# A change to a kernel

A Trainium2 kernel in raw Bass for eight cores. Each change is traced through the code before it is run; then its result is given, and at the end why.

## The inputs

From the reference program:

~~~python
D_MODEL = 1024
BATCH = 16
SEQ = 2048
DEPTH = 2
N_A_LAYERS = DEPTH // 2
N_B_LAYERS = DEPTH - N_A_LAYERS
CHUNK = 64
EPS = 1e-6
NEG_INF = -1e30
HEADS_A = 16
HEAD_DIM_A = D_MODEL // HEADS_A
LEFT_CHUNKS = 8
BAND = (LEFT_CHUNKS + 1) * CHUNK
MAX_REL = 128
HEADS_B = D_MODEL // 128
NOPE_DIM = 128
ROPE_DIM = 64
V_DIM = 128
Q_LORA = 768
KV_LORA = 256
ROPE_THETA = 10000.0
Q_BLOCK = 128
D_FF = ((8 * D_MODEL // 3 + 127) // 128) * 128
kernel_name = "yoco_chunked_relpos_mla_macaron"
def setup_inputs(seed: int = 0) -> dict:
    key = jax.random.key(seed)
    ks = jax.random.split(key, 24)
    def w(k, shape, fan_in):
        return jax.random.normal(k, shape, jnp.float32) * fan_in ** -0.5
    def gain(k, shape):
        return 1.0 + 0.05 * jax.random.normal(k, shape, jnp.float32)
    return {
        "x": jax.random.normal(ks[0], (BATCH, SEQ, D_MODEL), jnp.float32),
        "ffn1_norm": gain(ks[1], (DEPTH, D_MODEL)),
        "ffn1_w_in": w(ks[2], (DEPTH, D_MODEL, 2 * D_FF), D_MODEL),
        "ffn1_w_out": w(ks[3], (DEPTH, D_FF, D_MODEL), D_FF),
        "mix_norm": gain(ks[4], (DEPTH, D_MODEL)),
        "ffn2_norm": gain(ks[5], (DEPTH, D_MODEL)),
        "ffn2_w_in": w(ks[6], (DEPTH, D_MODEL, 2 * D_FF), D_MODEL),
        "ffn2_w_out": w(ks[7], (DEPTH, D_FF, D_MODEL), D_FF),
        "a_w_qkv": w(ks[8], (N_A_LAYERS, D_MODEL, 3 * HEADS_A * HEAD_DIM_A), D_MODEL),
        "a_rel_bias": 0.5 * jax.random.normal(ks[9], (N_A_LAYERS, HEADS_A, 2 * MAX_REL + 1), jnp.float32),
        "a_w_o": w(ks[10], (N_A_LAYERS, HEADS_A * HEAD_DIM_A, D_MODEL), HEADS_A * HEAD_DIM_A),
        "kv_norm": gain(ks[11], (D_MODEL,)),
        "kv_w_down": w(ks[12], (D_MODEL, KV_LORA + ROPE_DIM), D_MODEL),
        "kv_latent_norm": gain(ks[13], (KV_LORA,)),
        "kv_w_up": w(ks[14], (KV_LORA, HEADS_B * (NOPE_DIM + V_DIM)), KV_LORA),
        "b_w_dq": w(ks[15], (N_B_LAYERS, D_MODEL, Q_LORA), D_MODEL),
        "b_q_norm": gain(ks[16], (N_B_LAYERS, Q_LORA)),
        "b_w_uq": w(ks[17], (N_B_LAYERS, Q_LORA, HEADS_B * (NOPE_DIM + ROPE_DIM)), Q_LORA),
        "b_w_o": w(ks[18], (N_B_LAYERS, HEADS_B * V_DIM, D_MODEL), HEADS_B * V_DIM),
        "final_norm": gain(ks[19], (D_MODEL,)),
    }
~~~

## The kernel

This version passes the check below. Parts that the changes do not touch are left out, as marked.

~~~python
# ... lines 1 to 5 stand in the diff
F32 = mybir.dt.float32
BF16 = mybir.dt.bfloat16
AF = mybir.ActivationFunctionType
ALU = mybir.AluOpType
NCORES = 8
D = 1024
S = 2048
NSEQ = 2
T = NSEQ * S
NSB = T // 512
DFF = 2816
NJ = 22
# ... lines 18 to 23 left out
G_KV = 48
# ... lines 25 to 33 left out
class R:
    __slots__ = ('n', 'lw', 'rd')
    def __init__(self, n=''):
        self.n = n
        self.lw = None
        self.rd = []
class Op:
    __slots__ = ('eng', 'fn', 'deps', 'pos', 'chan', 'cidx', 'inc', 'cnt', 'rdeps')
class Sched:
    def __init__(self):
        self.ops = {e: [] for e in ENGS}
        self.chans = {}
    def add(self, eng, fn, rd=(), wr=(), chan=None):
        op = Op()
        op.eng = eng
        op.fn = fn
# ... lines 50 to 53 left out
        deps = set()
# ... lines 55 to 61 left out
        op.deps = deps
# ... lines 63 to 89 left out
    def emit(self, nc, stack, final_chans):
# ... lines 91 to 98 left out
        for e in ENGS:
# ... lines 100 to 104 left out
            sems[e] = stack.enter_context(nc.semaphore('s_' + e))
        csems = {}
        for ch in self.chans:
            csems[ch] = stack.enter_context(nc.semaphore('c_' + ch))
        ops = self.ops
        chans = self.chans
        def body_for(e):
            def body(eng):
# ... lines 113 to 132 left out
                if e == 'sp':
                    for ch in final_chans:
                        eng.wait_ge(csems[ch], 16 * chans[ch][0])
# ... lines 136 to 142 left out
def _pc(w, c):
    n = w.shape[1]
    return np.ascontiguousarray(w.reshape(c, 128, n).transpose(1, 0, 2)).reshape(128, c * n)
def build_weight_tiles(inp):
    tiles = []
    index = {}
    def put(name, arr):
        index[name] = len(tiles)
        tiles.append(arr)
    ffns = [(inp['ffn1_w_in'][0], inp['ffn1_w_out'][0]), (inp['ffn2_w_in'][0], inp['ffn2_w_out'][0]),
            (inp['ffn1_w_in'][1], inp['ffn1_w_out'][1]), (inp['ffn2_w_in'][1], inp['ffn2_w_out'][1])]
    for f, (w_in, w_out) in enumerate(ffns):
        for j in range(NJ):
            gu = np.concatenate([w_in[:, j * 128:(j + 1) * 128], w_in[:, DFF + j * 128:DFF + (j + 1) * 128]], axis=1)
            put(('f', f, 'in', j), _pc(gu, 8))
        for i in range(8):
            put(('f', f, 'out', i), _pc(w_out[:, i * 128:(i + 1) * 128], NJ))
    wqkv = inp['a_w_qkv'][0]
    for a in range(8):
        qk = np.concatenate([wqkv[:, a * 128:(a + 1) * 128], wqkv[:, 1024 + a * 128:1024 + (a + 1) * 128]], axis=1)
        put(('a', 'qk', a), _pc(qk, 8))
        put(('a', 'v', a), _pc(wqkv[:, 2048 + a * 128:2048 + (a + 1) * 128], 8))
    awo = inp['a_w_o'][0]
    for i in range(8):
        put(('a', 'o', i), _pc(awo[:, i * 128:(i + 1) * 128], 8))
    wd = inp['kv_w_down']
# ... lines 169 to 188 stand in the diff
    blob = np.zeros((len(tiles), 128, WT), np.float32)
    widths = {}
    for name, k in index.items():
        a = tiles[k]
        blob[k, :, :a.shape[1]] = a
        widths[name] = a.shape[1]
    return blob, index, widths
def tile_index():
    index = {}
    widths = {}
    k = 0
    def put(name, w):
        nonlocal k
        index[name] = k
        widths[name] = w
        k += 1
    for f in range(4):
        for j in range(NJ):
            put(('f', f, 'in', j), 2048)
        for i in range(8):
            put(('f', f, 'out', i), 2816)
    for a in range(8):
        put(('a', 'qk', a), 2048)
        put(('a', 'v', a), 1024)
# ... lines 213 to 223 stand in the diff
def build_consts(inp):
    def g8(v):
        return v.reshape(-1, 128).T
    gains = np.zeros((128, NG), np.float32)
    gains[:, 0:8] = g8(inp['ffn1_norm'][0])
    gains[:, 8:16] = g8(inp['ffn1_norm'][1])
    gains[:, 16:24] = g8(inp['mix_norm'][0])
    gains[:, 24:32] = g8(inp['mix_norm'][1])
    gains[:, 32:40] = g8(inp['ffn2_norm'][0])
    gains[:, 40:48] = g8(inp['ffn2_norm'][1])
    gains[:, 48:56] = g8(inp['kv_norm'])
    gains[:, 56:64] = g8(inp['final_norm'])
    gains[:, 64:66] = g8(inp['kv_latent_norm'])
    gains[:, 66:72] = g8(inp['b_q_norm'][0])
    tab = inp['a_rel_bias'][0]
    cvec = np.ascontiguousarray(np.broadcast_to(tab[:, 256][None, :], (128, 16))).astype(np.float32)
    j = np.arange(128)[:, None, None]
    dl = np.arange(2)[None, :, None]
    i = np.arange(128)[None, None, :]
    idx = np.clip(128 * dl + i - j, -128, 128) + 128
    bias = tab[:, idx]
    bias = bias.reshape(8, 2, 128, 2, 128).transpose(0, 2, 1, 3, 4)
    bias = np.ascontiguousarray(bias).reshape(8, 128, 512).astype(np.float32)
    half = 32
    freqs = (10000.0 ** (-np.arange(half, dtype=np.float32) / half)).astype(np.float32)
# ... lines 249 to 256 stand in the diff
    windex, wwidth, ntiles = tile_index()
    xT = nc.dram_tensor("xT", [D, T], F32, kind="ExternalInput").ap()
    wblob = nc.dram_tensor("wblob", [ntiles, 128, WT], F32, kind="ExternalInput").ap()
# ... lines 260 to 267 stand in the diff
    sch = Sched()
    stack = ExitStack()
# ... lines 270 to 277 stand in the diff
        wbf = [(sb_alloc("wbf%d" % i, [128, WT], BF16), R()) for i in range(4)]
        rstd = [(sb_alloc("rstd%d" % i, [128, 512], F32), R()) for i in range(2)]
        sg = [(sb_alloc("sg%d" % i, [128, 512], F32), R()) for i in range(2)]
        gains = sb_alloc("gains_sb", [128, NG], F32)
        gR = R()
        cvec = sb_alloc("cvec_sb", [128, 16], F32)
        cvR = R()
        ones = sb_alloc("ones_sb", [128, 128], BF16)
        onesR = R()
# ... lines 287 to 293 stand in the diff
        ones32 = sb_alloc("ones32_sb", [128, 128], F32)
        ones32R = R()
        sch.add('pool', lambda e: e.memset(ones32[:], 1.0), wr=[ones32R])
        ident = sb_alloc("ident_sb", [128, 128], BF16)
        identR = R()
        sch.add('pool', lambda e: e.dma_start(out=ident[:], in_=ident_d), wr=[identR], chan='ident')
        epsc = sb_alloc("eps_sb", [128, 8], F32)
        epsR = R()
        sch.add('pool', lambda e: e.memset(epsc[:], EPS), wr=[epsR])
        cnt = {}
        def nxt(name, n):
            v = cnt.get(name, 0)
            cnt[name] = v + 1
            return v % n
        arena_rs = []
        fence_ops = []
        def new_stage():
# ... lines 311 to 317 left out
            for d in ops:
                k = ('c', d.chan) if d.chan is not None else d.eng
                key = d.cidx if d.chan is not None else d.pos
                if k not in best or key > best[k][0]:
                    best[k] = (key, d)
            for d in fence_ops:
                k = ('c', d.chan) if d.chan is not None else d.eng
                key = d.cidx if d.chan is not None else d.pos
                if k not in best or key > best[k][0]:
                    best[k] = (key, d)
            del fence_ops[:]
            fence_ops.extend(v[1] for v in best.values())
            cur16[0] = 0
            cur32[0] = 0
        cur16 = [0]
        cur32 = [0]
        def AR(name=''):
            r = R(name)
# ... lines 336 to 341 stand in the diff
            assert cur16[0] <= A16N, cur16[0]
            return arena16[:, o:o + n]
        def a32(n):
            o = cur32[0]
# ... lines 346 to 353 stand in the diff
                sch.add('act', lambda e: e.activation(out, out, AF.Exp, scale=-1.0), wr, wr)
            else:
                sch.add('dve', lambda e: e.reciprocal(out, in_), rd, wr)
        def dma(out, in_, rd, wr, chan):
            return sch.add('sp', lambda e: e.dma_start(out=out, in_=in_), rd, wr, chan)
        steps = []
        def step(tiles, fn):
            steps.append((tiles, fn))
        def issue_tile(name, k):
# ... lines 363 to 365 left out
            wb, wbR = wbf[bi]
            src = wblob[windex[name], :, 0:w]
# ... lines 368 to 381 left out
        def xview(x, i, sb):
            return x[i * 128:(i + 1) * 128, sb * 512:(sb + 1) * 512]
        def norm_core(x3, xR, C, gcol, out3, outR, n, sq, defer=None):
# ... lines 385 to 392 left out
            ps, psR = P[7]
# ... lines 394 to 396 left out
            rs, rsR = rstd[k]
# ... lines 398 to 414 left out
        def load_norm(src, srcR, sb, gcol, out3, outR, sq):
            k = nxt('xn', 2)
            xs, xR = xn[k]
            x3 = xs[:].rearrange('p (c t) -> p c t', c=8)
            dma(x3, src.rearrange('(c p) t -> p c t', p=128)[:, :, sb * 512:(sb + 1) * 512],
                list(srcR[sb]), [xR], 'xn%d' % k)
            norm_core(x3, xR, 8, gcol, out3, outR, float(D), sq)
        def resid(po, poR, src, srcR, dst, dstR, i, sb, scale):
            k = nxt('rr', 3)
            r, rR = rr[k]
# ... lines 425 to 428 left out
        def ffn_stage(f, src, srcR, dst, dstR, gcol, final):
# ... lines 430 to 440 left out
            def norm_fn(b):
                def fn(_w):
                    for s in range(NSF):
                        load_norm(src, srcR, b * NSF + s, gcol, st['hn'][:, :, s * 512:(s + 1) * 512],
                                  st['hnR'][s], st['sq'])
                return fn
            def up_fn(b, j):
                def fn(w):
                    wb, wR = w[0]
                    w3 = wb[:, 0:2048].rearrange('p (c n) -> p c n', c=8)
                    hn = st['hn']
                    for s in range(NSF):
                        k = nxt('gu', 2)
                        pg, pgR = P[2 * k]
                        pu, puR = P[2 * k + 1]
                        for c in range(8):
                            MM(pg[:], w3[:, c, 0:128], hn[:, c, s * 512:(s + 1) * 512], c == 0, c == 7,
                               [wR, st['hnR'][s]], [pgR])
                        for c in range(8):
                            MM(pu[:], w3[:, c, 128:256], hn[:, c, s * 512:(s + 1) * 512], c == 0, c == 7,
                               [wR, st['hnR'][s]], [puR])
                        sgt, sgR = sg[k]
                        sch.add('act', lambda e, sgt=sgt, pg=pg: e.activation(sgt[:], pg[:], AF.Silu), [pgR], [sgR])
                        av = st['act'][:, j, s * 512:(s + 1) * 512]
                        sch.add('dve', lambda e, av=av, sgt=sgt, pu=pu: e.tensor_tensor(av, sgt[:], pu[:], ALU.mult),
                                [sgR, puR], [st['actR'][s]])
                return fn
            def down_fn(b, i):
                def fn(w):
                    wb, wR = w[0]
                    w3 = wb[:, 0:2816].rearrange('p (j n) -> p j n', j=NJ)
                    for s in range(NSF):
                        sb = b * NSF + s
                        k = nxt('ob', 3)
                        po, poR = P[4 + k]
                        for j in range(NJ):
                            MM(po[:], w3[:, j, :], st['act'][:, j, s * 512:(s + 1) * 512], j == 0, j == NJ - 1,
                               [wR, st['actR'][s]], [poR])
                        resid(po[:], poR, src, srcR, dst, dstR, i, sb, 0.5)
                        for _ in range(2):
                            if pend:
                                pend.pop(0)()
                    if i == 7:
                        while pend:
                            pend.pop(0)()
# ... lines 486 to 514 left out
                def fn(_w):
                    for s_ in ss:
                        sb = b * NSF + s_
                        k = nxt('xn', 2)
                        xs, xR = xn[k]
                        x3 = xs[:].rearrange('p (c t) -> p c t', c=8)
                        dma(x3, src.rearrange('(c p) t -> p c t', p=128)[:, :, sb * 512:(sb + 1) * 512],
                            list(srcR[sb]), [xR], 'xn%d' % k)
                        slots[(b, s_)] = k
                return fn
            def nm_fn(b, s_):
                def fn(_w):
                    xs, xR = xn[slots[(b, s_)]]
                    x3 = xs[:].rearrange('p (c t) -> p c t', c=8)
                    norm_core(x3, xR, 8, gcol, st['hn'][:, :, s_ * 512:(s_ + 1) * 512], st['hnR'][s_],
                              float(D), st['sq'], pend if b > 0 else None)
# ... lines 531 to 596 left out
        def a_stage(seq, src, srcR, dst, dstR):
# ... lines 598 to 657 left out
            def prologue_fn(w):
                for g in proj_groups(0, w):
                    g()
            step([('a', 'qk', 0), ('a', 'v', 0)], prologue_fn)
            def pair_fn(a):
                def fn(w):
# ... lines 664 to 673 left out
                    units = []
# ... lines 675 to 682 left out
                    def scores(u):
                        QB, hh, r, first, last = units[u]
                        kt = 4 * QB - 4 + r
                        c0, c1 = rng(r)
                        kb = u % 3
                        sp_, spR = SB3[kb]
                        pT, pTR = st['pT'][kb]
# ... lines 690 to 715 left out
                    def pv_(u):
                        QB, hh, r, first, last = units[u]
                        kt = 4 * QB - 4 + r
                        c0, c1 = rng(r)
                        pl = slice(hh * 64, hh * 64 + 64)
                        kb = u % 3
                        pT, pTR = st['pT'][kb]
                        ob = (2 * QB + hh) % 2
                        po, poR = P[2] if ob == 0 else P[6]
                        pd, pdR = P[7] if ob == 0 else P[0]
                        MM(po[:, c0:c1], v3[:, kt, :], pT[:, c0:c1], first, last, [vR, pTR], [poR])
                        MM(pd[:, c0:c1], ones[:], pT[:, c0:c1], first, last, [onesR, pTR], [pdR])
                        if last:
                            rk = nxt('rstd', 2)
                            rd_, rdR = rstd[rk]
                            RCP(rd_[pl, :], pd[pl, :], [pdR], [rdR], 'dve' if hh == 0 else 'act')
                            ao = st['ao']
# ... lines 733 to 736 left out
                    scores(1)
                    gi = 0
                    for u in range(len(units)):
                        if u + 2 < len(units):
                            scores(u + 2)
                        pv_(u)
                        want = (len(nxt_groups) * (u + 1)) // len(units)
                        while gi < want:
                            nxt_groups[gi]()
                            gi += 1
                return fn
            for a in range(8):
# ... lines 749 to 754 stand in the diff
            scale = float(192 ** -0.5)
# ... lines 756 to 778 stand in the diff
                st['cqR'] = [AR() for _ in range(4)]
# ... lines 780 to 831 stand in the diff
                    load_norm(src, srcR, t0 + sbl, G_MIX[1], st['ao'][:, :, sbl * 512:(sbl + 1) * 512],
                              st['aoR'][sbl], st['sq'])
            step([], qnorm_fn)
            def dq_fn(w):
                hn = st['ao']
                for sbl in range(4):
                    cs = slice(sbl * 512, (sbl + 1) * 512)
                    xk = nxt('xn', 2)
                    xs, xR = xn[xk]
                    x3 = xs[:].rearrange('p (c t) -> p c t', c=8)
# ... lines 842 to 947 stand in the diff
        stages = []
        stages.append(lambda dst, dR: ffn_stage(0, xT, xR_in, dst, dR, G_FFN1[0], False))
        stages.append(lambda dst, dR: [a_stage(q, xs_d[0], xsR[0], dst, dR) for q in range(NSEQ)])
        stages.append(lambda dst, dR: ffn_stage(1, xs_d[1], xsR[1], dst, dR, G_FFN2[0], False))
        stages.append(lambda dst, dR: ffn_stage(2, xs_d[2], xsR[2], dst, dR, G_FFN1[1], False))
        stages.append(lambda dst, dR: [b_stage(q, xs_d[2], xsR[2], xs_d[3], xsR[3], dst, dR) for q in range(NSEQ)])
        stages.append(lambda dst, dR: ffn_stage(3, xs_d[4], xsR[4], xs_d[5], xsR[5], G_FFN2[1], True))
        nst = min(upto, len(stages))
        for k in range(nst):
            if k == nst - 1:
                stages[k](outT, outR)
# ... lines 959 to 962 left out
        for tiles, fn in steps:
            first_tile.append(len(tile_seq))
            tile_seq.extend(tiles)
        issued = {}
        nissued = 0
        for m, (tiles, fn) in enumerate(steps):
            a = first_tile[m]
            lim = min(len(tile_seq), a + 4)
            while nissued < lim:
# ... lines 972 to 978 stand in the diff
        stats['maxchan'] = max(v[0] for v in sch.chans.values())
        stats['nsem'] = len(sch.chans) + 5
    return nc, stats
def make_in_maps(inputs):
    inp = {k: np.asarray(v, dtype=np.float32) for k, v in inputs.items()}
    blob, index, widths = build_weight_tiles(inp)
    i2, w2, nt = tile_index()
    assert i2 == index and w2 == widths and nt == blob.shape[0]
    gains, cvec, bias, cosT, sinT = build_consts(inp)
    x = inp['x']
# ... lines 989 to 994 left out
def kernel(**inputs):
    in_maps = make_in_maps(inputs)
    nc, _ = build_program()
# ... lines 998 to 1002 left out
    return np.concatenate(outs, axis=0).astype(np.float32)
~~~

## The check

Each version is built for the chip and then run in the instruction-level simulator with its race detector on. The run must end, and the outputs must be finite and agree with the reference within bounds. A version can fail by a data race, a semaphore race, a deadlock, NaN or inf, wrong values, a read of memory that it has not written, or a refusal by the build. The simulator fills memory that was never written with NaN and refuses most reads of bytes that still belong to an earlier tile.

## Change 1, to the kernel above

~~~diff
--- before.py
+++ after.py
@@ -1,5 +1,6 @@
 import numpy as np
 from contextlib import ExitStack
+from functools import partial
 import concourse.bass as bass
 import concourse.mybir as mybir
 from concourse.bass_utils import run_bass_kernel_spmd
@@ -169,20 +170,20 @@
     put(('b', 'dckv'), _pc(wd[:, 0:256], 8))
     perm = np.concatenate([np.arange(32, 64), np.arange(0, 32)])
     rope = wd[:, 256:320]
-    put(('b', 'drope'), _pc(np.concatenate([rope, rope[:, perm]], axis=1), 8))
+    put(('b', 'drope'), _pc(np.concatenate([rope, rope, rope[:, perm], rope[:, perm]], axis=1), 8))
     wdq = inp['b_w_dq'][0]
     for m in range(3):
         put(('b', 'dq', m), _pc(wdq[:, m * 256:(m + 1) * 256], 8))
-    wup = inp['kv_w_up']
-    wuq = inp['b_w_uq'][0]
-    for h in range(8):
-        wk = _pc(wup[:, h * 256:h * 256 + 128], 2)
-        wv = _pc(wup[:, h * 256 + 128:h * 256 + 256], 2)
-        wqn = _pc(wuq[:, h * 192:h * 192 + 128], 6)
-        qr = wuq[:, h * 192 + 128:h * 192 + 192]
-        wqr = _pc(qr, 6)
-        wqs = _pc(qr[:, perm], 6)
-        put(('b', 'head', h), np.concatenate([wk, wv, wqn, wqr, wqs], axis=1))
+    wup = inp['kv_w_up'].reshape(256, 8, 2, 128)
+    wuq = inp['b_w_uq'][0].reshape(768, 8, 192)
+    for h in range(0, 8, 2):
+        wk = _pc(wup[:, h:h + 2, 0].reshape(256, 256), 2)
+        wv = _pc(wup[:, h:h + 2, 1].reshape(256, 256), 2)
+        qr = wuq[:, h:h + 2, 128:192]
+        wqr = _pc(qr.reshape(768, 128), 6)
+        wqs = _pc(qr[:, :, perm].reshape(768, 128), 6)
+        put(('b', 'kvr', h // 2), np.concatenate([wk, wv, wqr, wqs], axis=1))
+        put(('b', 'qn', h // 2), _pc(wuq[:, h:h + 2, 0:128].reshape(768, 256), 6))
     bwo = inp['b_w_o'][0]
     for i in range(8):
         put(('b', 'o', i), _pc(bwo[:, i * 128:(i + 1) * 128], 8))
@@ -213,11 +214,12 @@
     for i in range(8):
         put(('a', 'o', i), 1024)
     put(('b', 'dckv'), 2048)
-    put(('b', 'drope'), 1024)
+    put(('b', 'drope'), 2048)
     for m in range(3):
         put(('b', 'dq', m), 2048)
-    for h in range(8):
-        put(('b', 'head', h), 2048)
+    for h in range(4):
+        put(('b', 'kvr', h), 2560)
+        put(('b', 'qn', h), 1536)
     for i in range(8):
         put(('b', 'o', i), 1024)
     return index, widths, k
@@ -249,8 +251,8 @@
     ang = np.arange(S, dtype=np.float32)[:, None] * freqs[None, :]
     cos = np.cos(ang).astype(np.float32).T
     sin = np.sin(ang).astype(np.float32).T
-    cosT = np.ascontiguousarray(np.concatenate([cos, cos], axis=0))
-    sinT = np.ascontiguousarray(np.concatenate([-sin, sin], axis=0))
+    cosT = np.ascontiguousarray(np.concatenate([cos, cos, cos, cos], axis=0))
+    sinT = np.ascontiguousarray(np.concatenate([-sin, sin, -sin, sin], axis=0))
     return gains, cvec, bias, cosT, sinT
 def build_program(upto=99):
     nc = bass.Bass("TRN2", target_bir_lowering=False)
@@ -260,8 +262,8 @@
     gains_d = nc.dram_tensor("gains", [128, NG], F32, kind="ExternalInput").ap()
     cvec_d = nc.dram_tensor("cvec", [128, 16], F32, kind="ExternalInput").ap()
     bias_d = nc.dram_tensor("biasA", [8, 128, 512], F32, kind="ExternalInput").ap()
-    cos_d = nc.dram_tensor("cosT", [64, S], F32, kind="ExternalInput").ap()
-    sin_d = nc.dram_tensor("sinT", [64, S], F32, kind="ExternalInput").ap()
+    cos_d = nc.dram_tensor("cosT", [128, S], F32, kind="ExternalInput").ap()
+    sin_d = nc.dram_tensor("sinT", [128, S], F32, kind="ExternalInput").ap()
     ident_d = nc.dram_tensor("ident", [128, 128], F32, kind="ExternalInput").ap()
     outT = nc.dram_tensor("outT", [D, T], F32, kind="ExternalOutput").ap()
     xs_d = [nc.dram_tensor("xs%d" % i, [D, T], F32, kind="Internal").ap() for i in range(6)]
@@ -270,8 +272,6 @@
     with stack:
         def sb_alloc(name, shape, dt):
             return stack.enter_context(nc.sbuf_tensor(name, shape, dt))
-        def ps_alloc(name):
-            return stack.enter_context(nc.psum_tensor(name, [128, 512], F32))
         xn = [(sb_alloc("xn%d" % i, [128, 8 * 512], F32), R()) for i in range(2)]
         rr = [(sb_alloc("rr%d" % i, [128, 512], F32), R()) for i in range(3)]
         stg = [(sb_alloc("stg%d" % i, [128, WT], F32), R()) for i in range(3)] if CAST != 'dma' else None
@@ -287,7 +287,11 @@
         A16N = 66560 if CAST == 'dma' else 48128
         arena16 = sb_alloc("arena16", [128, A16N], BF16)
         arena32 = sb_alloc("arena32", [128, 2048], F32)
-        P = [(ps_alloc("ps%d" % i), R()) for i in range(8)]
+        psum = stack.enter_context(nc.psum_tensor("ps", [128, 4096], F32))
+        P = [(psum[:, i * 512:(i + 1) * 512], R()) for i in range(8)]
+        def bank_pair(i):
+            return psum[:, i * 512:(i + 2) * 512].rearrange('p (h t) -> p h t', h=2), [P[i][1], P[i + 1][1]]
+        rcs = [(stack.enter_context(nc.sbuf_tensor("rc%d" % i, [128, 8], F32)), R()) for i in range(2)]
         sch.add('sp', lambda e: e.dma_start(out=gains[:], in_=gains_d), wr=[gR], chan='gains')
         sch.add('sp', lambda e: e.dma_start(out=cvec[:], in_=cvec_d), wr=[cvR], chan='cvec')
         sch.add('pool', lambda e: e.memset(ones[:], 1.0), wr=[onesR])
@@ -336,6 +340,13 @@
             r.rd = list(fence_ops)
             arena_rs.append(r)
             return r
+        def AR_over(olds):
+            r = AR()
+            for o in olds:
+                if o.lw is not None:
+                    r.rd.append(o.lw)
+                r.rd.extend(o.rd)
+            return r
         def a16(n):
             o = cur16[0]
             cur16[0] += n
@@ -346,8 +357,15 @@
             cur32[0] += n
             assert cur32[0] <= 2048
             return arena32[:, o:o + n]
-        def MM(out, lhsT, rhs, start, stop, rd, wr):
-            sch.add('pe', lambda e: e.matmul(out, lhsT, rhs, start=start, stop=stop), rd, wr)
+        def MM(out, lhsT, rhs, start, stop, rd, wr, skip=False):
+            sch.add('pe', lambda e: e.matmul(out, lhsT, rhs, start=start, stop=stop, skip_group_check=skip), rd, wr)
+        last_fill = [None]
+        def fill(ap, value, rd, wr):
+            op = sch.add('pool', lambda e: e.memset(ap, value), rd, wr)
+            key = (ap.start_partition(), ap.partition_size())
+            if last_fill[0] is not None and last_fill[0][0] != key:
+                op.deps.add(last_fill[0][1])
+            last_fill[0] = (key, op)
         def RCP(out, in_, rd, wr, mode=None):
             if (mode or RECIP) == 'act':
                 sch.add('act', lambda e: e.activation(out, in_, AF.Ln), rd, wr)
@@ -749,6 +767,53 @@
                 step([('a', 'qk', a + 1), ('a', 'v', a + 1)] if a + 1 < 8 else [], pair_fn(a))
             for i in range(8):
                 step([('a', 'o', i)], wo_fn(st, i, src, srcR, dst, dstR, t0))
+        def wo_steps(st, wkey, src, srcR, dst, dstR, t0):
+            slots = [xn[k // 8][0][:, (k % 8) * 512:(k % 8 + 1) * 512] for k in range(16)]
+            order = [(i, sbl) for i in range(8) for sbl in range(4)]
+            ws = {}
+            def begin():
+                ws['R'] = [R() for _ in range(16)]
+                for k in range(16):
+                    xR = xn[k // 8][1]
+                    ws['R'][k].lw = xR.lw
+                    ws['R'][k].rd = list(xR.rd)
+                for n in range(16):
+                    load(n)
+            def load(n):
+                if n < len(order):
+                    i, sbl = order[n]
+                    k = n % 16
+                    dma(slots[k], xview(src, i, t0 + sbl), [srcR[t0 + sbl][i]], [ws['R'][k]], 'wl%d' % k)
+            def out_fn(i):
+                def fn(w):
+                    wb, wR = w[0]
+                    w3 = wb[:, 0:1024].rearrange('p (a n) -> p a n', a=8)
+                    ao = st['ao']
+                    for sbl in range(4):
+                        n = i * 4 + sbl
+                        k = n % 16
+                        po, poR = P[nxt('wob', 8)]
+                        for a in range(8):
+                            MM(po[:], w3[:, a, :], ao[:, a, sbl * 512:(sbl + 1) * 512], a == 0, a == 7,
+                               [wR, st['aoR'][sbl]], [poR])
+                        r, rR = slots[k], ws['R'][k]
+                        sch.add('dve', lambda e, r=r, po=po: e.tensor_tensor(r, po[:], r, ALU.add), [poR, rR], [rR])
+                        dma(xview(dst, i, t0 + sbl), r, [rR], [dstR[t0 + sbl][i]], 'ws%d' % k)
+                        if n >= 8:
+                            load(n + 8)
+                    if i == 7:
+                        for k in range(16):
+                            xR = xn[k // 8][1]
+                            if k % 8 == 0:
+                                xR.lw = None
+                                xR.rd = []
+                            if ws['R'][k].lw is not None:
+                                xR.rd.append(ws['R'][k].lw)
+                            xR.rd.extend(ws['R'][k].rd)
+                return fn
+            for i in range(8):
+                step([wkey + (i,)], out_fn(i))
+            return begin
         def b_stage(seq, kvsrc, kvsrcR, src, srcR, dst, dstR):
             st = {}
             t0 = seq * 4
@@ -756,23 +821,20 @@
             def load_tab(sbl):
                 tk = nxt('tab', 2)
                 tb, tbR = st['tab'][tk]
-                dma(tb[0:64, 0:512], cos_d[:, sbl * 512:(sbl + 1) * 512], [], [tbR], 'tab%d' % tk)
-                dma(tb[0:64, 512:1024], sin_d[:, sbl * 512:(sbl + 1) * 512], [], [tbR], 'tab%d' % tk)
+                dma(tb[:, 0:512], cos_d[:, sbl * 512:(sbl + 1) * 512], [], [tbR], 'tab%d' % tk)
+                dma(tb[:, 512:1024], sin_d[:, sbl * 512:(sbl + 1) * 512], [], [tbR], 'tab%d' % tk)
                 return tb, tbR
-            def rope_out(pr, prR, psw, pswR, tb, tbR, out_ap, outR):
-                if nxt('ropet', 2) == 0:
-                    (t1, t1R), (t2, t2R) = sg[0], sg[1]
-                else:
-                    (t1, t1R), (t2, t2R) = rstd[0], rstd[1]
-                sch.add('dve', lambda e: e.tensor_tensor(t1[0:64, :], pr[0:64, :], tb[0:64, 0:512], ALU.mult),
-                        [prR, tbR], [t1R])
-                sch.add('dve', lambda e: e.tensor_tensor(t2[0:64, :], psw[0:64, :], tb[0:64, 512:1024], ALU.mult),
-                        [pswR, tbR], [t2R])
-                sch.add('dve', lambda e: e.tensor_tensor(out_ap, t1[0:64, :], t2[0:64, :], ALU.add),
-                        [t1R, t2R], [outR])
+            def rope_part(part, p, pR, tb, tbR):
+                t, tR = (sg, rstd)[part][st['rope'] % 2]
+                sch.add('dve', lambda e: e.tensor_tensor(t[:], p[:], tb[:, part * 512:(part + 1) * 512], ALU.mult),
+                        [pR, tbR], [tR])
+            def rope_sum(out_ap, outR):
+                (t1, t1R), (t2, t2R) = sg[st['rope'] % 2], rstd[st['rope'] % 2]
+                st['rope'] += 1
+                sch.add('dve', lambda e: e.tensor_tensor(out_ap, t1[:], t2[:], ALU.add), [t1R, t2R], [outR])
             def setup(_w):
                 new_stage()
-                st['sq'] = [(a16(4096).rearrange('p (c t) -> p c t', c=8), AR()) for _ in range(2)]
+                st['rope'] = 0
                 st['ao'] = a16(8 * S).rearrange('p (c t) -> p c t', c=8)
                 st['aoR'] = [AR() for _ in range(4)]
                 st['cq'] = a16(6 * S).rearrange('p (c t) -> p c t', c=6)
@@ -780,52 +842,49 @@
                 st['ckv'] = a16(2 * S).rearrange('p (c t) -> p c t', c=2)
                 st['ckvR'] = [AR() for _ in range(4)]
                 st['kr'] = (a16(S), AR())
-                st['kn'] = (a16(S), AR())
-                st['vh'] = (a16(S).rearrange('p (t n) -> p t n', n=128), AR())
-                st['qn'] = (a16(S), AR())
-                st['qr'] = (a16(S), AR())
-                st['pT'] = [(a16(512), AR()) for _ in range(3)]
-                for nm in ('kr', 'qr'):
-                    buf, bR = st[nm]
-                    sch.add('pool', (lambda buf: lambda e: e.memset(buf[64:128, :], 0.0))(buf), [], [bR])
+                st['osb'] = [(a16(1024).rearrange('p (i d) -> p i d', i=8), AR()) for _ in range(2)]
+                st['base'] = cur16[0]
+                st['sq'] = [(a16(4096).rearrange('p (c t) -> p c t', c=8), AR()) for _ in range(2)]
+                st['hkv'] = a16(8 * S).rearrange('p (c t) -> p c t', c=8)
+                st['hkvR'] = [AR() for _ in range(4)]
                 st['tab'] = [(a32(1024), AR()) for _ in range(2)]
                 for sbl in range(4):
-                    load_norm(kvsrc, kvsrcR, t0 + sbl, G_KV, st['ao'][:, :, sbl * 512:(sbl + 1) * 512],
-                              st['aoR'][sbl], st['sq'])
+                    load_norm(kvsrc, kvsrcR, t0 + sbl, G_KV, st['hkv'][:, :, sbl * 512:(sbl + 1) * 512],
+                              st['hkvR'][sbl], st['sq'])
             step([], setup)
             def ckv_fn(w):
                 wb, wR = w[0]
                 w3 = wb[:, 0:2048].rearrange('p (c n) -> p c n', c=8)
-                hn = st['ao']
+                hn = st['hkv']
                 for sbl in range(4):
                     cs = slice(sbl * 512, (sbl + 1) * 512)
                     xk = nxt('xn', 2)
                     xs, xR = xn[xk]
                     x3 = xs[:].rearrange('p (c t) -> p c t', c=8)
                     for m in range(2):
-                        k = nxt('pj', 2)
-                        pp, ppR = P[k]
+                        pp, ppR = P[nxt('pj', 2)]
                         for c in range(8):
                             MM(pp[:], w3[:, c, m * 128:(m + 1) * 128], hn[:, c, cs], c == 0, c == 7,
-                               [wR, st['aoR'][sbl]], [ppR])
-                        sch.add('dve', lambda e, pp=pp, m=m, x3=x3: e.tensor_copy(x3[:, m, :], pp[:]), [ppR], [xR])
+                               [wR, st['hkvR'][sbl]], [ppR])
+                        sch.add('act', lambda e, pp=pp, m=m, x3=x3: e.activation(x3[:, m, :], pp[:], AF.Copy),
+                                [ppR], [xR])
                     norm_core(x3[:, 0:2, :], xR, 2, G_LAT, st['ckv'][:, :, cs], st['ckvR'][sbl], 256.0, st['sq'])
             step([('b', 'dckv')], ckv_fn)
             def krope_fn(w):
                 wb, wR = w[0]
-                w3 = wb[:, 0:1024].rearrange('p (c n) -> p c n', c=8)
-                hn = st['ao']
+                w3 = wb[:, 0:2048].rearrange('p (c n) -> p c n', c=8)
+                hn = st['hkv']
                 kr, krR = st['kr']
                 for sbl in range(4):
                     cs = slice(sbl * 512, (sbl + 1) * 512)
                     tb, tbR = load_tab(sbl)
-                    pr, prR = P[2]
-                    psw, pswR = P[3]
-                    for c in range(8):
-                        MM(pr[0:64, :], w3[:, c, 0:64], hn[:, c, cs], c == 0, c == 7, [wR, st['aoR'][sbl]], [prR])
-                    for c in range(8):
-                        MM(psw[0:64, :], w3[:, c, 64:128], hn[:, c, cs], c == 0, c == 7, [wR, st['aoR'][sbl]], [pswR])
-                    rope_out(pr, prR, psw, pswR, tb, tbR, kr[0:64, cs], krR)
+                    for part in range(2):
+                        pp, ppR = P[2 + part]
+                        for c in range(8):
+                            MM(pp[:], w3[:, c, part * 128:(part + 1) * 128], hn[:, c, cs], c == 0, c == 7,
+                               [wR, st['hkvR'][sbl]], [ppR])
+                        rope_part(part, pp, ppR, tb, tbR)
+                    rope_sum(kr[:, cs], krR)
             step([('b', 'drope')], krope_fn)
             def qnorm_fn(_w):
                 for sbl in range(4):
@@ -842,106 +901,174 @@
                     for m in range(6):
                         wb, wR = w[m // 2]
                         w3 = wb[:, 0:2048].rearrange('p (c n) -> p c n', c=8)
-                        k = nxt('pj', 2)
-                        pp, ppR = P[k]
+                        pp, ppR = P[nxt('pj', 2)]
                         for c in range(8):
                             MM(pp[:], w3[:, c, (m % 2) * 128:(m % 2 + 1) * 128], hn[:, c, cs], c == 0, c == 7,
                                [wR, st['aoR'][sbl]], [ppR])
-                        sch.add('dve', lambda e, pp=pp, m=m, x3=x3: e.tensor_copy(x3[:, m, :], pp[:]), [ppR], [xR])
+                        sch.add('act', lambda e, pp=pp, m=m, x3=x3: e.activation(x3[:, m, :], pp[:], AF.Copy),
+                                [ppR], [xR])
                     norm_core(x3[:, 0:6, :], xR, 6, G_QN, st['cq'][:, :, cs], st['cqR'][sbl], 768.0, st['sq'])
             step([('b', 'dq', 0), ('b', 'dq', 1), ('b', 'dq', 2)], dq_fn)
-            def head_fn(h):
+            def proj_groups(hp, w, banks):
+                (wa, waR), (wn, wnR) = w
+                wk = wa[:, 0:512].rearrange('p (c n) -> p c n', c=2)
+                wv = wa[:, 512:1024].rearrange('p (c n) -> p c n', c=2)
+                wr = wa[:, 1024:2560].rearrange('p (s c n) -> p s c n', s=2, c=6)
+                wq = wn[:, 0:1536].rearrange('p (c n) -> p c n', c=6)
+                ckv, cq = st['ckv'], st['cq']
+                (kn, knR), (vv, vvR), (qn, qnR), (qr, qrR) = st['heads'][hp % 2]
+                groups = []
+                def bank():
+                    return P[banks[nxt('bpj', 4) % len(banks)]]
+                for sbl in range(4):
+                    cs = slice(sbl * 512, (sbl + 1) * 512)
+                    cR = st['ckvR'][sbl]
+                    qR_ = st['cqR'][sbl]
+                    def g_k(hh, cs=cs, cR=cR):
+                        pp, ppR = bank()
+                        for c in range(2):
+                            MM(pp[:], wk[:, c, hh * 128:(hh + 1) * 128], ckv[:, c, cs], c == 0, c == 1, [waR, cR], [ppR])
+                        sch.add('dve', lambda e: e.tensor_copy(kn[:, hh, cs], pp[:]), [ppR], [knR])
+                    def g_v(half, sbl=sbl, cR=cR):
+                        pp, ppR = bank()
+                        kt = sbl * 4 + half * 2
+                        for t in range(2):
+                            tok = slice((kt + t) * 128, (kt + t + 1) * 128)
+                            for c in range(2):
+                                MM(pp[:, t * 256:(t + 1) * 256], ckv[:, c, tok], wv[:, c, :], c == 0, c == 1,
+                                   [waR, cR], [ppR])
+                        sch.add('dve', lambda e: e.tensor_copy(
+                            vv[:, kt:kt + 2, :, 0:128], pp[:].rearrange('p (t h n) -> p t h n', t=2, h=2)),
+                            [ppR], [vvR])
+                    def g_q(hh, cs=cs, qR_=qR_):
+                        pp, ppR = bank()
+                        for c in range(6):
+                            MM(pp[:], wq[:, c, hh * 128:(hh + 1) * 128], cq[:, c, cs], c == 0, c == 5, [wnR, qR_], [ppR])
+                        sch.add('dve', lambda e: e.tensor_copy(qn[:, hh, cs], pp[:]), [ppR], [qnR])
+                    def g_r(part, cs=cs, qR_=qR_, sbl=sbl):
+                        if part == 0:
+                            st['tb'] = load_tab(sbl)
+                        pp, ppR = bank()
+                        for c in range(6):
+                            MM(pp[:], wr[:, part, c, :], cq[:, c, cs], c == 0, c == 5, [waR, qR_], [ppR])
+                        rope_part(part, pp, ppR, *st['tb'])
+                        if part == 1:
+                            rope_sum(qr[:, cs], qrR)
+                    groups += [partial(g_k, 0), partial(g_k, 1), partial(g_v, 0), partial(g_v, 1),
+                               partial(g_q, 0), partial(g_q, 1), partial(g_r, 0), partial(g_r, 1)]
+                return groups
+            def prologue_fn(w):
+                olds = st['hkvR'] + [r for _, r in st['sq']]
+                cur16[0] = st['base']
+                st['heads'] = []
+                for _ in range(2):
+                    kn = (a16(2 * S).rearrange('p (h t) -> p h t', h=2), AR_over(olds))
+                    vv = (a16(16 * 2 * 130).rearrange('p (t h n) -> p t h n', h=2, n=130), AR_over(olds))
+                    qn = (a16(2 * S).rearrange('p (h t) -> p h t', h=2), AR_over(olds))
+                    qr = (a16(S), AR_over(olds))
+                    st['heads'].append((kn, vv, qn, qr))
+                    fill(vv[0][:, :, :, 128:130], 1.0, [], [vv[1]])
+                for g in proj_groups(0, w, [4, 5, 6, 7]):
+                    g()
+            step([('b', 'kvr', 0), ('b', 'qn', 0)], prologue_fn)
+            items = []
+            for hp in range(4):
+                for Q in range(4):
+                    for kt in range(4 * Q + 4):
+                        items.append(('u', hp, Q, kt))
+            n = 0
+            while n < len(items):
+                if items[n][0] == 'u' and items[n][3] == 4 * items[n][2] + 3:
+                    while len(items) < n + 4:
+                        items.append(('x', 3, 3, 0))
+                    items.insert(n + 4, ('t', items[n][1], items[n][2], 0))
+                n += 1
+            pT = [(rr[k][0][:].bitcast(BF16).rearrange('p (h t) -> p h t', h=2), rr[k][1]) for k in range(3)]
+            def pre(n):
+                if n >= len(items):
+                    return
+                kind, hp, Q, kt = items[n]
+                if kind == 'x':
+                    return
+                s2, sRs = bank_pair(2 * (n % 2))
+                if kind == 't':
+                    osb, osR = st['osb'][(4 * hp + Q) % 2]
+                    for i in range(8):
+                        MM(s2[:, i // 4, (i % 4) * 128:(i % 4 + 1) * 128], osb[:, i, :], ident[:], True, True,
+                           [osR, identR], [sRs[i // 4]])
+                    ao = st['ao']
+                    sch.add('act', lambda e: e.activation(
+                        ao[:, 2 * hp:2 * hp + 2, Q * 512:(Q + 1) * 512], s2[:, :, :], AF.Copy), sRs, [st['aoR'][Q]])
+                    return
+                (kn, knR), _, (qn, qnR), (qr, qrR) = st['heads'][hp % 2]
+                kr, krR = st['kr']
+                c0 = max(kt - 4 * Q, 0) * 128
+                qs = slice(Q * 512 + c0, (Q + 1) * 512)
+                ks = slice(kt * 128, (kt + 1) * 128)
+                for hh in range(2):
+                    MM(s2[:, hh, c0:512], kn[:, hh, ks], qn[:, hh, qs], True, False, [knR, qnR], [sRs[hh]])
+                for hh in range(2):
+                    pl = slice(hh * 64, hh * 64 + 64)
+                    MM(s2[:, hh, c0:512], kr[pl, ks], qr[pl, qs], False, True, [krR, qrR], [sRs[hh]])
+                p2, pR = pT[n % 3]
+                sch.add('act', lambda e: e.activation(p2[:, :, c0:512], s2[:, :, c0:512], AF.Exp, scale=scale),
+                        sRs, [pR])
+                if kt >= 4 * Q:
+                    fill(p2[64:128, :, c0:c0 + 64], 0.0, [], [pR])
+            def post(n):
+                kind, hp, Q, kt = items[n]
+                if kind != 'u':
+                    return
+                _, (vv, vvR), _, _ = st['heads'][hp % 2]
+                p2, pR = pT[n % 3]
+                j0 = max(kt - 4 * Q, 0)
+                for hh in range(2):
+                    for j in range(j0, 4):
+                        i = hh * 4 + j
+                        po, poR = P[4 + i // 3]
+                        k = (i % 3) * 129
+                        MM(po[:, k:k + 129], p2[:, hh, j * 128:(j + 1) * 128], vv[:, kt, hh, 0:129],
+                           kt == 0 and i % 3 == 0, kt == 4 * Q + j, [vvR, pR], [poR], True)
+                if kt == 4 * Q + 3:
+                    osb, osR = st['osb'][(4 * hp + Q) % 2]
+                    rc, rcR = rcs[(4 * hp + Q) % 2]
+                    for b in range(3):
+                        po, poR = P[4 + b]
+                        m = min(8 - 3 * b, 3)
+                        p3 = po[:, 0:m * 129].rearrange('p (i c) -> p i c', c=129)
+                        r3 = rc[:, 3 * b:3 * b + m].unsqueeze(2)
+                        sch.add('dve', lambda e, p3=p3, r3=r3: e.reciprocal(r3, p3[:, :, 128:129]), [poR], [rcR])
+                        sch.add('dve', lambda e, p3=p3, r3=r3, b=b, m=m: e.tensor_tensor(
+                            osb[:, 3 * b:3 * b + m, :], p3[:, :, 0:128], r3.to_broadcast([128, m, 128]), ALU.mult),
+                            [poR, rcR], [osR])
+            wo_begin = []
+            def pair_fn(hp):
                 def fn(w):
-                    wb, wR = w[0]
-                    wk = wb[:, 0:256].rearrange('p (c n) -> p c n', c=2)
-                    wv = wb[:, 256:512].rearrange('p (c n) -> p c n', c=2)
-                    wqn = wb[:, 512:1280].rearrange('p (c n) -> p c n', c=6)
-                    wqr = wb[:, 1280:1664].rearrange('p (c n) -> p c n', c=6)
-                    wqs = wb[:, 1664:2048].rearrange('p (c n) -> p c n', c=6)
-                    ckv = st['ckv']
-                    cq = st['cq']
-                    kn, knR = st['kn']
-                    vh, vhR = st['vh']
-                    qn, qnR = st['qn']
-                    qr, qrR = st['qr']
-                    kr, krR = st['kr']
-                    for sbl in range(4):
-                        cs = slice(sbl * 512, (sbl + 1) * 512)
-                        cR = st['ckvR'][sbl]
-                        qR_ = st['cqR'][sbl]
-                        k = nxt('pj', 2)
-                        pp, ppR = P[k]
-                        for c in range(2):
-                            MM(pp[:], wk[:, c, :], ckv[:, c, cs], c == 0, c == 1, [wR, cR], [ppR])
-                        sch.add('act', lambda e, pp=pp, cs=cs: e.activation(kn[:, cs], pp[:], AF.Copy), [ppR], [knR])
-                        k = nxt('pj', 2)
-                        pp, ppR = P[k]
-                        for tt in range(4):
-                            tok = slice(sbl * 512 + tt * 128, sbl * 512 + (tt + 1) * 128)
-                            for c in range(2):
-                                MM(pp[:, tt * 128:(tt + 1) * 128], ckv[:, c, tok], wv[:, c, :], c == 0, c == 1,
-                                   [wR, cR], [ppR])
-                        sch.add('act', lambda e, pp=pp, sbl=sbl: e.activation(
-                            vh[:, sbl * 4:(sbl + 1) * 4, :], pp[:].rearrange('p (t n) -> p t n', n=128), AF.Copy),
-                            [ppR], [vhR])
-                        k = nxt('pj', 2)
-                        pp, ppR = P[k]
-                        for c in range(6):
-                            MM(pp[:], wqn[:, c, :], cq[:, c, cs], c == 0, c == 5, [wR, qR_], [ppR])
-                        sch.add('act', lambda e, pp=pp, cs=cs: e.activation(qn[:, cs], pp[:], AF.Copy), [ppR], [qnR])
-                        tb, tbR = load_tab(sbl)
-                        pr, prR = P[2] if sbl % 2 == 0 else P[6]
-                        psw, pswR = P[3] if sbl % 2 == 0 else P[7]
-                        for c in range(6):
-                            MM(pr[0:64, :], wqr[:, c, :], cq[:, c, cs], c == 0, c == 5, [wR, qR_], [prR])
-                        for c in range(6):
-                            MM(psw[0:64, :], wqs[:, c, :], cq[:, c, cs], c == 0, c == 5, [wR, qR_], [pswR])
-                        rope_out(pr, prR, psw, pswR, tb, tbR, qr[0:64, cs], qrR)
-                    units = [(Q, kt) for Q in range(4) for kt in range(4 * Q + 4)]
-                    def scores(u):
-                        Q, kt = units[u]
-                        c0 = max(kt - 4 * Q, 0) * 128
-                        kb = u % 3
-                        sp_, spR = (P[4], P[5], P[0])[kb]
-                        qs = slice(Q * 512 + c0, (Q + 1) * 512)
-                        MM(sp_[:, c0:512], kn[:, kt * 128:(kt + 1) * 128], qn[:, qs], True, False,
-                           [knR, qnR], [spR])
-                        MM(sp_[:, c0:512], kr[:, kt * 128:(kt + 1) * 128], qr[:, qs], False, True,
-                           [krR, qrR], [spR])
-                        pT, pTR = st['pT'][kb]
-                        sch.add('act', lambda e: e.activation(pT[:, c0:512], sp_[:, c0:512], AF.Exp, scale=scale),
-                                [spR], [pTR])
-                        if kt >= 4 * Q:
-                            sch.add('pool', lambda e: e.memset(pT[64:128, c0:c0 + 64], 0.0), [], [pTR])
-                    def pv_(u):
-                        Q, kt = units[u]
-                        c0 = max(kt - 4 * Q, 0) * 128
-                        kb = u % 3
-                        pT, pTR = st['pT'][kb]
-                        nkt = 4 * Q + 4
-                        po, poR = P[6] if Q % 2 == 0 else P[2]
-                        pd, pdR = P[7] if Q % 2 == 0 else P[3]
-                        MM(po[:, c0:512], vh[:, kt, :], pT[:, c0:512], kt == 0, kt == nkt - 1, [vhR, pTR], [poR])
-                        MM(pd[:, c0:512], ones[:], pT[:, c0:512], kt == 0, kt == nkt - 1, [onesR, pTR], [pdR])
-                        if kt == nkt - 1:
-                            rk = nxt('rstd', 2)
-                            rd_, rdR = rstd[rk]
-                            RCP(rd_[:], pd[:], [pdR], [rdR])
-                            ao = st['ao']
-                            sch.add('dve', lambda e: e.tensor_tensor(
-                                ao[:, h, Q * 512:(Q + 1) * 512], po[:], rd_[:], ALU.mult),
-                                [poR, rdR], [st['aoR'][Q]])
-                    scores(0)
-                    scores(1)
-                    for u in range(len(units)):
-                        if u + 2 < len(units):
-                            scores(u + 2)
-                        pv_(u)
+                    groups = proj_groups(hp + 1, w, [7]) if hp + 1 < 4 else []
+                    mine = [n for n in range(len(items)) if items[n][1] == hp and items[n][0] == 'u']
+                    nexts = [n for n in range(len(items)) if items[n][1] == hp + 1 and items[n][0] == 'u']
+                    lo = mine[0] if hp else 0
+                    hi = nexts[0] if nexts else len(items)
+                    if hp == 0:
+                        pre(0)
+                        pre(1)
+                    if hp == 3:
+                        wo_begin[0]()
+                    gi = 0
+                    for n in range(lo, hi):
+                        if n == hi - 2:
+                            while gi < len(groups):
+                                groups[gi]()
+                                gi += 1
+                        pre(n + 2)
+                        if gi < len(groups):
+                            groups[gi]()
+                            gi += 1
+                        post(n)
                 return fn
-            for h in range(8):
-                step([('b', 'head', h)], head_fn(h))
-            for i in range(8):
-                step([('b', 'o', i)], wo_fn(st, i, src, srcR, dst, dstR, t0))
+            for hp in range(4):
+                step([('b', 'kvr', hp + 1), ('b', 'qn', hp + 1)] if hp + 1 < 4 else [], pair_fn(hp))
+            wo_begin.append(wo_steps(st, ('b', 'o'), src, srcR, dst, dstR, t0))
         xR_in = dram_rs()
         xsR = [dram_rs() for _ in range(6)]
         outR = dram_rs()
@@ -972,7 +1099,7 @@
                 issued[nissued] = issue_tile(tile_seq[nissued], nissued)
                 nissued += 1
             fn([issued[a + k] for k in range(len(tiles))])
-        final_chans = [ch for ch in sch.chans if ch.startswith('rs') or ch.startswith('fo') or ch.startswith('xs')]
+        final_chans = [ch for ch in sch.chans if ch.startswith(('rs', 'fo', 'xs', 'ws'))]
         sch.emit(nc, stack, final_chans)
         stats = {e: len(sch.ops[e]) for e in ENGS}
         stats['maxcnt'] = {e: max([op.cnt for op in sch.ops[e]] + [0]) for e in ENGS}
~~~

### Trace

1. The diff in order.
- Imports: adds `partial`.
- Weights: `drope` widens to 2048; eight `head` tiles become four `kvr` (2560) and four `qn` (1536).
- `cosT`/`sinT` grow from 64 to 128 rows.
- PSUM becomes one [128, 4096] tensor sliced into `P`, with `bank_pair`; `rcs` adds two [128, 8] tiles.
- New helpers: `AR_over`, the `skip` argument of `MM`, `fill`.
- `wo_steps`: xn cut into 16 slots, channels `wl*` and `ws*`.
- `b_stage`: 128-row rope, `hkv`, head pairs overlaid from `st['base']`, `items` pipeline, pT in `rr`, P[4..6] with three outputs per bank, transposes through `ident`.
- `final_chans` gains `ws`.

2. Weight layout. `wk` is `_pc` of [256, 256] with c=2, 512 columns; `wv` the same; `wqr` and `wqs` are 6*128 = 768 each. 512+512+768+768 = 2560, matching the declared width and `wa[:, 1024:2560]` read as s=2, c=6, n=128. `qn` is 6*256 = 1536. Both index builders emit kvr then qn per pair. Since 2816-wide tiles already fit a slot, 2560 does too. `drope` columns are rope, rope, swapped, swapped; part 0 meets cos and part 1 meets [-sin, sin, -sin, sin], so both 64-row halves of `kr` hold the old rotation. For `qr`, the halves are the two heads.

3. Space. Old arena use: 8192+16384+12288+4096+5*2048+1536 = 52736, above 48128, so the passing code has CAST 'dma' and A16N 66560. New base: 16384+12288+4096+2048+2048 = 36864. With sq and hkv: 36864+8192+16384 = 61440. After the overlay: each head pair takes 4096+4160+4096+2048 = 14400, two give 28800, total 65664. Both fit.
SBUF bytes per partition, with WT 2816: wbf 22528, xn 32768, rr 6144, rstd and sg 8192, arenas 133120+8192, small constants 1440 (gains at 80 columns), rcs 64: total 212448. The Trainium skill gives about 208 KiB usable, 212992 bytes. It fits, with a few hundred bytes over. PSUM is 16 KiB exactly.

4. Does the overlay write over live hkv or sq? `AR_over(olds)` copies each old `lw` and `rd` into the new region's `rd`. It runs in `prologue_fn`, after ckv, krope, qnorm and dq have registered their accesses; no later `norm_core` in this stage uses sq. The new regions also enter `arena_rs` through `AR()`, so the next `new_stage` fences them. Closed.

5. Item list. There are 160 units and 16 't' items. First: index 3 is kt 3 of Q 0, so 't' goes to index 7. Across pairs: after the last unit n of a pair come Q0 kt 0..2 of the next, then 't' at n+4. Last: unit index 174, 'x' at 175..177, 't' at 178, length 179. Index 178 is traced by `pre(n + 2)` at n=176, inside hi=179. A 't' for unit n is traced at loop index n+2, after `post(n)` wrote `osb`. No item is missed.

6. Slots. `pre(n + 2)` uses pT[(n+2)%3], last read in `post(n-1)`, already traced. Score banks are 2*(n%2) and the next one; the previous ACT read there was traced by `pre(n)`. Both carry R objects, including rr's own, so earlier residual DMAs on rr are ordered too. On diagonal units, `fill` writes `p2[64:128, :, c0:c0+64]` after Exp, and `post` starts at j0, so unwritten columns below c0 are not read.

7. Next-pair projections: 32 groups, one per trip, flushed at n == hi-2 before `pre(hi)`, the first reader of the new pair. Pair 0 has about 43 trips. They use only P[7], while outputs are in P[4..6] and scores in P[0..3]. They write `heads[(hp+1)%2]`, whose readers were traced in pair hp-1. The late-called closures bind sbl, cs and region by default arguments. Closed.

8. Three accumulation groups in one bank. At kt=0, j runs 0..3: i=0 has start in P[4], and i=1, 2 do not; i=3 starts P[5]; i=6 starts P[6]. The Trainium skill's PSUM page permits start only on the first matmul of the bank, later groups finding clear bits and overwriting, provided the columns are disjoint. Columns 0, 129, 258 wide 129 are disjoint and end at 387. Later kt never starts. Stop falls at kt = 4Q+j, the true last key tile. The next Q's start waits on DVE's reads through poR. In `g_v` and 't', each short group ends before the next start, so cleared bits harm nothing.

9. Row tiles. Rope matmuls have K=64 at partitions 0 and 64. Could the two row tiles run together in one bank? They write `s2[:, 0]` and `s2[:, 1]`, distinct banks; neighbouring full-K matmuls occupy both row groups. The PSUM page's collision condition does not arise.

10. New reads. Column 128 of `vv` is filled with 1.0 before `g_v`, which writes only 0:128 after it by vvR. All 128 rows of `kr`, `qr` and the table are written. `osb` receives 3+3+2 entries. `rc` entries are written before use; DVE takes one PSUM input and one SBUF broadcast, legal. The two-bank ACT reads are supported on trn2. `fill` touches only SBUF, so Pool is legal. Whether `bitcast`, `unsqueeze`, `to_broadcast`, `start_partition` and `skip_group_check` exist cannot be seen.

11. `wo_steps`. `begin` loads n=0..15 at pair 3, after dq's last xn use, with xn's lw and rd copied to each slot. At n=8, `load(16)` takes slot 0, whose store n=0 is already traced; n=23 loads 31; later calls stop at `n < len(order)`. Each add precedes its store. On channel ws0, store 16 follows load 16, which waits for store 0, so counts on one channel do not overlap; wl0 likewise. At i=7 all slot accesses merge back into xR, so sequence 1's `load_norm` waits. Final waits cover `ws`. Thirty-two more semaphores stay modest beside the 256 on the core, of which some are reserved, though hidden channel names cannot be listed.

12. Deadlock: every dependency points backward in tracing order and each queue follows it, including Pool's weight loads before fills. Weight lookahead of four reuses slots a-2 and a-1, last read in the previous step. `fill`'s added edge also points backward. No cycle.

13. No fault is found. The riskiest access is the unstarted matmul into a shared bank at P[4 + i // 3], closed by `kt == 0 and i % 3 == 0` over disjoint columns; next is the xn split, closed by the merge at `i == 7`. What remains is unseen builder methods and the tight SBUF margin. A pass is forecast.

Verdict before the run: it passes the check (chance of passing: 80 in 100).

### Result

The version passed the check. It also gave the right result on a Trainium2 chip.

## Why change 1 passed

A near version failed with a data race:

~~~text
RaceCondition: Serialization hazard (Pool instruction with Q7 core 4 writing SBUF partitions 64-79 then Pool instruction with Q7 core 0 writing SBUF partitions 64-79): the earlier instruction is Pool instruction #1151 and engine Pool is only synchronized with Pool instructions through #1150 when the current instruction issues; two Q7 cores both reading, or both writing, the same 16 SBUF partitions at the same time can corrupt data and hang the Pool engine (seen on trn2 hardware). Make the Pool engine wait for the earlier instruction's completion before it issues the current one.
Earlier instruction:
[cut]
~~~

From that version to this one (the hunks that bear on the fault; 2 others are left out):

~~~diff
--- before.py
+++ after.py
@@ -360,4 +360,11 @@
         def MM(out, lhsT, rhs, start, stop, rd, wr, skip=False):
             sch.add('pe', lambda e: e.matmul(out, lhsT, rhs, start=start, stop=stop, skip_group_check=skip), rd, wr)
+        last_fill = [None]
+        def fill(ap, value, rd, wr):
+            op = sch.add('pool', lambda e: e.memset(ap, value), rd, wr)
+            key = (ap.start_partition(), ap.partition_size())
+            if last_fill[0] is not None and last_fill[0][0] != key:
+                op.deps.add(last_fill[0][1])
+            last_fill[0] = (key, op)
         def RCP(out, in_, rd, wr, mode=None):
             if (mode or RECIP) == 'act':
@@ -961,5 +968,5 @@
                     qr = (a16(S), AR_over(olds))
                     st['heads'].append((kn, vv, qn, qr))
-                    sch.add('pool', lambda e, v=vv[0]: e.memset(v[:, :, :, 128:130], 1.0), [], [vv[1]])
+                    fill(vv[0][:, :, :, 128:130], 1.0, [], [vv[1]])
                 for g in proj_groups(0, w, [4, 5, 6, 7]):
                     g()
@@ -1006,8 +1015,8 @@
                         sRs, [pR])
                 if kt >= 4 * Q:
-                    sch.add('pool', lambda e: e.memset(p2[64:128, :, c0:c0 + 64], 0.0), [], [pR])
+                    fill(p2[64:128, :, c0:c0 + 64], 0.0, [], [pR])
             def post(n):
                 kind, hp, Q, kt = items[n]
-                if kind == 't':
+                if kind != 'u':
                     return
                 _, (vv, vvR), _, _ = st['heads'][hp % 2]
~~~

The easiest place to break was the Pool engine. In `prologue_fn`, `vv[0][:, :, :, 128:130]` starts at partition 0, so core 4 writes partitions 64-79. In `pre`, `p2[64:128, :, c0:c0 + 64]` starts at 64, so core 0 writes them. The message states the deciding rule: Pool must wait for the earlier instruction when two Q7 cores would both read, or both write, the same 16 partitions. The GPSIMD page agrees that consecutive Pool instructions are no barrier between cores.

The near version issued plain memsets. Likely #1151 is the second `vv` memset. The first, likely #1150, is ordered indirectly: `g_v`'s DVE copy into `heads[0]` waits on it, and the scores and Exp before the `p2` memset follow later DVE copies. Nothing in that chain touches `heads[1]`. The regions `vv[1]` and `pR` differ, so no data dependency helps.

`fill` compares start and size, (0, 128) against (64, 64), and adds `op.deps.add(last_fill[0][1])`. This also covers sequence 1's `vv` fills after sequence 0's last `p2` fill. How `emit` turns a same-engine dependency into a wait is left out; the pass shows that it does.

The old `b_stage` memsets all started at 64, so they could not form this pair among themselves.

The trace in hindsight. The forecast was right, but its reasons missed the main hazard. Step 10's "`fill` touches only SBUF, so Pool is legal" and step 12's backward edge are true, yet neither asks which cores write partitions 64-79.

Step 12 is false in "reuses slots a-2 and a-1": after the three-tile `dq` step, `lim` admits three tiles, replacing a-3 to a-1. No cycle follows. Step 1's "P[4..6] with three outputs per bank" is false for P[6], which holds only i = 6 and 7; step 10's 3+3+2 is right.

The recounts of 65664, 179 items, 43 trips and column 387 hold. Steps 5 to 8 and 11 soundly close the pipeline, bank and slot risks. Step 3 rested on left-out `WT`, step 12 on left-out slot choice. The result settles the doubts over builder methods, SBUF space and semaphore count.

To carry over. When a change adds Pool memsets with a different start partition from others nearby, map each to its Q7 cores and find the wait or explicit drain that orders every pair in which two different cores write the same 16-partition group, even when their buffers differ.
